# A change to a kernel

A Trainium2 kernel in raw Bass. Each change is traced through the code before it is run; then its result is given, and at the end why.

## The inputs

From the reference program:

~~~python
D_MODEL = 1024
BATCH = 1
SEQ = 512
DEPTH = 1
GRID_W = 64
CTX_LEN = 256
N_DIR = 2
N_MOD = 6
NORM_EPS = 1e-6
RWKV_HEAD = 64
RWKV_HEADS = 8
D_RWKV = RWKV_HEADS * RWKV_HEAD
LORA_W = 64
LORA_A = 64
LORA_G = 128
RWKV_COLS = 3 * D_RWKV + LORA_W + LORA_A + LORA_G
GN_EPS = 64e-5
MLSTM_HEADS = 4
MLSTM_DQK = 64
MLSTM_DV = 128
D_MLSTM_QK = MLSTM_HEADS * MLSTM_DQK
D_MLSTM = MLSTM_HEADS * MLSTM_DV
MLSTM_CHUNK = 64
IN_SIZES = (RWKV_COLS, 2 * D_MLSTM_QK, D_MLSTM, N_DIR * MLSTM_HEADS, N_DIR * MLSTM_HEADS, D_MLSTM, D_MODEL, D_MODEL)
IN_COLS = RWKV_COLS + 2 * D_MLSTM_QK + 2 * D_MLSTM + 2 * N_DIR * MLSTM_HEADS + 2 * D_MODEL
PEER_HEADS = 8
N_KEYS = 128
N_EXPERTS = N_KEYS * N_KEYS
PEER_TOPK = 16
PEER_QDIM = 256
KEY_DIM = PEER_QDIM // 2
PEER_BLOCK = 128
kernel_name = "hybrid_rwkv7_mlstm_peer_dit_layer"
~~~

The reference program's inputs, by name, type and shape:

~~~text
x: float32 [1, 512, 1024]
c: float32 [1, 1024]
ctx: float32 [1, 256, 1024]
c_ctx: float32 [1024]
ada_w: float32 [1, 1024, 6144]
ada_b: float32 [1, 6144]
norm1_g: float32 [1, 1024]
w_in: float32 [1, 1024, 5392]
rwkv_conv: float32 [1, 3, 1792]
rwkv_w0: float32 [1, 2, 512]
rwkv_w_up: float32 [1, 2, 64, 512]
rwkv_a0: float32 [1, 2, 512]
rwkv_a_up: float32 [1, 2, 64, 512]
rwkv_g_up: float32 [1, 128, 512]
rwkv_k_k: float32 [1, 512]
rwkv_k_a: float32 [1, 512]
rwkv_r_k: float32 [1, 512]
rwkv_ln_w: float32 [1, 512]
rwkv_ln_b: float32 [1, 512]
mlstm_conv: float32 [1, 3, 512]
mlstm_i_b: float32 [1, 2, 4]
mlstm_f_b: float32 [1, 2, 4]
mlstm_norm_g: float32 [1, 512]
w_branch_a: float32 [1, 512, 1024]
w_branch_b: float32 [1, 512, 1024]
w_out: float32 [1, 1024, 1024]
norm2_g: float32 [1, 1024]
peer_wq: float32 [1, 1024, 2048]
peer_keys: float32 [1, 8, 2, 128, 128]
peer_u: float32 [1, 16384, 1024]
peer_v: float32 [1, 16384, 1024]
final_g: float32 [1024]
~~~

## The kernel

This version passes the check below. Parts that the changes do not touch are left out, as marked.

~~~python
from contextlib import ExitStack
import numpy as np
import concourse.bass as bass
from concourse import mybir
F32 = mybir.dt.float32
F32R = mybir.dt.float32r
U32 = mybir.dt.uint32
ALU = mybir.AluOpType
ACT = mybir.ActivationFunctionType
AX = mybir.AxisListType
P = 128
D = 1024
# ... lines 13 to 22 left out
C = 64
# ... lines 24 to 27 left out
MC = 128
# ... lines 29 to 31 left out
class Count:
    def __init__(self, eng, sem):
        self.eng, self.sem, self.n = eng, sem, 0
    def __call__(self, ins):
        ins.then_inc(self.sem, 1)
        self.n += 1
        self.eng.wait_ge(self.sem, self.n)
class Steps:
    def __init__(self, sem, names):
        self.sem, self.names = sem, list(names)
    def start(self, eng):
        eng.sem_inc(self.sem, 1)
    def wait(self, eng, i, name):
        eng.wait_ge(self.sem, i * len(self.names) + (self.names.index(name) + 2))
    def wait_last(self, eng, i):
        eng.wait_ge(self.sem, i * len(self.names) + 1)
    def mark(self, ins):
        ins.then_inc(self.sem, 1)
def product(pe, out, wh, wl, xh, xl, first, last):
    pe.matmul(out, wh, xh, start=first, stop=False)
# ... lines 52 to 72 left out
class Modulation:
# ... lines 74 to 100 left out
    def turn(self, pe):
# ... lines 102 to 115 left out
def phase_modulation(nc, a, b, h_dram):
    with ExitStack() as ctx:
        sb = alloc(nc, ctx)
        def sem(name):
            return b.semaphore(nc, name)
# ... lines 121 to 149 left out
        def _(act):
# ... lines 151 to 160 left out
            for j in range(KT):
                act.wait_ge(scaled, 2 * j + 2)
                for s, (lo, hi) in enumerate(((0, TX), (TX, TX + TC))):
# ... lines 164 to 173 left out
        def _(pe):
# ... lines 175 to 183 left out
            mod.turn(pe)
        @block.vector
        def _(v):
# ... lines 187 to 192 left out
            link(v.reciprocal(rs[:], rs[:]))
# ... lines 194 to 197 left out
            for k in range(KT):
                for s, (src, lo, hi) in enumerate(((xx, 0, TX), (xc, TX, TX + TC))):
                    v.scalar_tensor_tensor(out=h[:, k, lo:hi], in0=src[:, k, :], scalar=scale[:, s, k:k + 1],
                                           in1=rs[:, lo:hi], op0=ALU.mult, op1=ALU.mult).then_inc(scaled, 1)
def phase_projection(nc, a, b):
    with ExitStack() as ctx:
        sb = alloc(nc, ctx)
        def sem(name):
            return b.semaphore(nc, name)
# ... lines 207 to 257 left out
        def _(act):
            act.wait_ge(small_in, 32)
            for k in range(2):
                act.sem_inc(taps[k], 1)
# ... lines 262 to 266 left out
            with act.Fori(0, n_r) as i:
                for k in range(2):
                    act.wait_ge(mm_done[k], i + 1)
                    t = i * 2 + k
                    act.activation(b.fX[:, bass.ds(t, 1), :], ps_x[k][:].unsqueeze(1), ACT.Copy,
                                   scale=cw[:, bass.ds(t, 1), 1]).then_inc(centre[k], 1)
                    act.activation(b.fC[:, bass.ds(t, 1), :], ps_c[k][:, 0:TC].unsqueeze(1), ACT.Copy,
                                   scale=cw[:, bass.ds(t, 1), 1]).then_inc(centre[k], 1)
# ... lines 275 to 286 left out
        def _(v):
            with v.Fori(0, n_r) as i:
                for k in range(2):
# ... lines 290 to 292 left out
                    o = b.fX[:, bass.ds(t, 1), :].rearrange("p o (r w) -> p (o r) w", w=GRID_W)
                    zc, oc = ps_c[k][:, 0:TC], b.fC[:, bass.ds(t, 1), :].rearrange("p o w -> p (o w)")
                    v.scalar_tensor_tensor(out=o[:, :, 1:], in0=z[:, :, :-1], scalar=cw[:, bass.ds(t, 1), 0],
                                           in1=o[:, :, 1:], op0=ALU.mult, op1=ALU.add)
                    v.scalar_tensor_tensor(out=oc[:, 1:], in0=zc[:, :-1], scalar=cw[:, bass.ds(t, 1), 0],
                                           in1=oc[:, 1:], op0=ALU.mult, op1=ALU.add).then_inc(one, 1)
                    v.wait_ge(one, i * 2 + k + 1)
                    v.scalar_tensor_tensor(out=o[:, :, :-1], in0=z[:, :, 1:], scalar=cw[:, bass.ds(t, 1), 2],
                                           in1=o[:, :, :-1], op0=ALU.mult, op1=ALU.add)
                    v.scalar_tensor_tensor(out=oc[:, :-1], in0=zc[:, 1:], scalar=cw[:, bass.ds(t, 1), 2],
# ... lines 303 to 319 left out
def phase_values(nc, a, b):
    with ExitStack() as ctx:
        sb = alloc(nc, ctx)
        def sem(name):
            return b.semaphore(nc, name)
# ... lines 325 to 369 left out
        def _(v):
            v.memset(b.vM[:, :, :, DV:], 1.0).then_inc(ones_col, 1)
            link = Count(v, dve)
            for s, (z, n) in enumerate(((b.qX, TX), (b.qC, TC))):
# ... lines 374 to 383 left out
def rwkv_masks():
    r = np.arange(C)
    out = np.zeros((C, 2, N_MASKS, C), np.float32)
    for z in range(2):
        first = (lambda s, t: s < t) if z == 0 else (lambda s, t: s > t)
        s_t = first(r[:, None], r[None, :])
# ... lines 390 to 397 left out
        for n, size in enumerate(LEVELS):
            out[:, z, M_OFF + n] = off(size) & t_s
    return np.concatenate([out, out], 0)
def phase_rwkv_features(nc, a, b, f, T, tag):
    nch = T // C
    with ExitStack() as ctx:
        sb = alloc(nc, ctx)
        def sem(name):
            return b.semaphore(nc, name + tag)
# ... lines 407 to 411 left out
        first = sb("w65_first" + tag, [P, nch, C + 1])
# ... lines 413 to 427 left out
        def _(act):
# ... lines 429 to 431 left out
            act.activation(tmp[:], b.kk[:, :, 0:T], ACT.Square).then_inc(sq_done, 1)
            for z in range(2):
                for c in range(PAIRS):
# ... lines 435 to 444 left out
                    act.activation(b.qa[:, z, c, 0:T], ps[2 * (n % 2) + 1][:, 0:T], ACT.Tanh,
# ... lines 446 to 465 left out
        def _(v):
# ... lines 467 to 471 left out
            for c in range(PAIRS):
                m = v.tensor_scalar(b.kk[:, c, 0:T], f[:, 4 + c, :], vecs[:, 4, c:c + 1], None, ALU.mult)
            m.then_inc(sq_in, 1)
            link(v.memset(first[:], 0.0))
            link(v.memset(first[:, :, 0:1], 1.0))
            for z in range(2):
# ... lines 478 to 482 left out
                for c in range(PAIRS):
                    v.wait_ge(dec_done, z * PAIRS + c + 1)
                    w = w65[:, c].rearrange("p n t -> p (n t)")
                    g = b.G[:, z, c, 0:nch * (C + 1)]
                    if z:
                        w, g = w[:, ::-1], g[:, ::-1]
                    v.tensor_tensor_scan(out=g, data0=w, data1=first[:].rearrange("p n t -> p (n t)"), initial=0.0,
# ... lines 490 to 496 left out
            link(v.reciprocal(tmp[:], tmp[:]))
            link(v.tensor_tensor(b.kk[:, :, 0:T], b.kk[:, :, 0:T], tmp[:], ALU.mult))
            for z in range(2):
                v.wait_ge(a_done, (z + 1) * PAIRS)
                qa, ke = b.qa[:, z, :, 0:T], b.ke[:, z, :, 0:T]
                link(v.tensor_scalar(qa, qa, 0.5, 0.5, ALU.mult, ALU.add))
                for c in range(PAIRS):
                    m = v.tensor_scalar(ke[:, c], qa[:, c], vecs[:, 5, c:c + 1], one_ka[:, c:c + 1], ALU.mult, ALU.add)
                link(m)
                link(v.tensor_tensor(ke, ke, f[:, 4:8, :], ALU.mult))
                link(v.tensor_tensor(qa, qa, b.kk[:, :, 0:T], ALU.mult))
def phase_rwkv_scan(nc, a, b, f, T, tag, need_out):
    nch = T // C
    with ExitStack() as ctx:
        sb = alloc(nc, ctx)
        def sem(name):
            return b.semaphore(nc, name + tag)
        def each(name, shape):
            return [sb(f"{name}{g}" + tag, shape) for g in range(2)]
        RW = 3 * C
        pr, ginv = each("pr", [P, PAIRS, RW]), each("ginv", [P, PAIRS, C])
        diagonal = {n: each(n, [P, PAIRS, P]) for n in ("pd", "qs", "ks", "vs", "lt", "mt", "qt", "kt", "ti", "td", "xd")}
        pd, qs, ks, vs, lt, mt, qt, kt, ti, td, xd = diagonal.values()
        at, bt, vv, ro = (each(n, [P, PAIRS, C]) for n in ("at", "bt", "vv", "ro"))
        rr, uu, st, tm = (each(n, [P, PAIRS, C]) for n in ("rr", "uu", "st", "tm"))
        psw = [[ctx.enter_context(nc.psum_tensor(f"ps_rs{g}{k}" + tag, [P, 2, 512], F32)) for k in range(2)]
# ... lines 523 to 529 stand in the diff
                                          if x + str(s) != f"ti{LEVELS[-1]}"] + ["s1", "s2"])
        act_names = ["lt", "qt", "kt", "ti", "v", "r", "u"] + ["out"] * need_out
        pe_s = [Steps(sem(f"rws_pe{g}"), pe_names) for g in range(2)]
# ... lines 533 to 542 stand in the diff
        def mask(g, m, shape):
            ap = b.masks[:, g, m, :]
            for _ in shape[1:-1]:
                ap = ap.unsqueeze(1)
            return ap.to_broadcast(shape)
        def wide(g, k, lo):
            return psw[g][k][:, :, 0:2 * RW].rearrange("p b (m x) -> p b m x", x=RW)[:, :, :, lo:lo + C]
        def quad(t):
            return t[:].rearrange("p (b m) x -> p b m x", b=2)
        def blocks(t):
            for h in range(2):
                part = slice(h * C, (h + 1) * C)
                yield part, t[part, :, part]
        def both_blocks(eng_op, t):
            for part, block_ in blocks(t):
                m = eng_op(part, block_)
            return m
        def flat(t):
            return t[:].rearrange("p m x -> p (m x)")
        def quad_part(ap):
            return ap.rearrange("p (b m) x -> p b m x", b=2)
        def in_chunks(eng, body):
            with eng.Fori(0, nch - 1) as i:
                body(i, True)
            body(nch - 1, False)
        @block.gpsimd
        def _(g_):
# ... lines 570 to 575 stand in the diff
            for g in range(2):
                act_s[g].start(act)
                act.activation(pr[g][:, :, 2 * C:], b.unit[:].unsqueeze(1).to_broadcast([P, PAIRS, C]),
                               ACT.Copy).then_inc(unit, 1)
            def values(n, g):
                copy_s[g].mark(both_blocks(lambda part, o: act.activation(
                    o, f[part, 8:12, bass.ds(start_of(n, g, C), C)], ACT.Copy), vs[g]))
            def keys(n, g):
                prep_s[g].wait(act, n, "rho" if need_out else "p")
                copy_s[g].mark(both_blocks(lambda part, o: act.activation(o, pr[g][part, :, 0:C], ACT.Copy), pd[g]))
                if need_out:
                    copy_s[g].mark(act.activation(ro[g][:], pr[g][:, :, C:2 * C], ACT.Copy))
            for g in range(2):
                copy_s[g].start(act)
                values(0, g)
                keys(0, g)
            def body(i, more):
                for g in range(2):
                    pe_s[g].wait(act, i, "Q")
                    dve_s[g].wait(act, i, "bt" if need_out else "tt_m")
                    act_s[g].mark(both_blocks(lambda part, o: act.activation(
                        quad_part(o), wide(g, 0, 0)[part], ACT.Copy), lt[g]))
                    act_s[g].mark(both_blocks(lambda part, o: act.activation(
                        quad_part(o), wide(g, 0, 2 * C)[part], ACT.Copy, scale=-1.0), qt[g]))
                for g in range(2):
                    pe_s[g].wait(act, i, "K")
                    dve_s[g].wait(act, i, "at" if need_out else "mt")
                    act_s[g].mark(both_blocks(lambda part, o: act.activation(
                        quad_part(o), wide(g, 1, 2 * C)[part], ACT.Copy), kt[g]))
                for g in range(2):
                    pe_s[g].wait(act, i, "T")
                    act_s[g].mark(act.activation(flat(ti[g]), psw[g][0][:, 0, :], ACT.Copy))
                    pe_s[g].wait(act, i, "V")
                    act_s[g].mark(act.activation(vv[g][:], psw[g][0][:, 1, 0:PAIRS * C].rearrange(
                        "p (m x) -> p m x", m=PAIRS), ACT.Copy))
                if more:
                    for g in range(2):
                        values(i + 1, g)
                for g in range(2):
                    pe_s[g].wait(act, i, "R")
                    act_s[g].mark(act.activation(rr[g][:], psw[g][0][:, 0, 0:PAIRS * C].rearrange(
                        "p (m x) -> p m x", m=PAIRS), ACT.Copy))
                for g in range(2):
                    pe_s[g].wait(act, i, "U")
                    act_s[g].mark(act.activation(uu[g][:], psw[g][1][:, 1, 0:PAIRS * C].rearrange(
                        "p (m x) -> p m x", m=PAIRS), ACT.Copy))
                if need_out:
                    for g in range(2):
                        pe_s[g].wait(act, i, "O")
                        act_s[g].mark(act.activation(b.rwo[:, g, :, bass.ds(start_of(i, g, C), C)],
                                                     psw[g][0][:, 0, 0:PAIRS * C].rearrange("p (m x) -> p m x", m=PAIRS),
                                                     ACT.Copy))
                if more:
                    for g in range(2):
                        keys(i + 1, g)
            in_chunks(act, body)
        @block.tensor
        def _(pe):
            for g in range(2):
                pe_s[g].start(pe)
# ... lines 636 to 638 left out
            def body(i, more):
                for k, (name, step, buf) in enumerate((("Q", "q", qs), ("K", "k", ks))):
                    for g in range(2):
                        if k == 0:
                            prep_s[g].wait(pe, i, prep_names[-1])
                            dve_s[g].wait_last(pe, i)
                            act_s[g].wait_last(pe, i)
                        pe.sem_inc(turn, 1)
                        for m in range(PAIRS):
                            mm = pe.matmul(psw[g][k][:, m // 2, (m % 2) * RW:(m % 2 + 1) * RW],
                                           buf[g][:, m, :], pr[g][:, m, :], start=True, stop=True)
                        pe_s[g].mark(mm)
                for g in range(2):
                    dve_s[g].wait(pe, i, "bt" if need_out else "td")
                    act_s[g].wait(pe, i, "qt")
                    copy_s[g].wait(pe, i, "vs")
                    pe.sem_inc(turn, 1)
# ... lines 656 to 658 left out
                    pe_s[g].mark(mm)
# ... lines 660 to 662 left out
                    pe_s[g].mark(mm)
                for n, s in enumerate(LEVELS):
                    for g in range(2):
# ... lines 666 to 669 left out
                        pe.sem_inc(turn, 1)
# ... lines 671 to 673 left out
                        pe_s[g].mark(mm)
                    for g in range(2):
# ... lines 676 to 678 left out
                        pe.sem_inc(turn, 1)
                        if s != LEVELS[-1]:
# ... lines 681 to 683 left out
                            pe_s[g].mark(mm)
# ... lines 685 to 687 left out
                        pe_s[g].mark(mm)
                for g in range(2):
                    act_s[g].wait(pe, i, "v")
                    copy_s[g].wait(pe, i, copy_names[-1])
                    pe.sem_inc(turn, 1)
# ... lines 693 to 696 left out
                    pe_s[g].mark(mm)
                for g in range(2):
                    dve_s[g].wait(pe, i, f"td{LEVELS[-1]}")
                    act_s[g].wait(pe, i, "r")
                    pe.sem_inc(turn, 1)
# ... lines 702 to 704 left out
                    pe_s[g].mark(mm)
                for g in range(2):
                    act_s[g].wait(pe, i, "u")
                    pe.sem_inc(turn, 1)
                    if need_out:
# ... lines 710 to 714 left out
                        pe_s[g].mark(mm)
                    for m in range(PAIRS):
                        o = psw[g][1][:, 1, m * C:(m + 1) * C]
                        pe.matmul(o, kt[g][:, m, :], vv[g][:, m, :], start=True, stop=False)
                        mm = pe.matmul(o, qt[g][:, m, :], uu[g][:, m, :], start=False, stop=True)
                    pe_s[g].mark(mm)
            in_chunks(pe, body)
        @block.vector
        def _(v):
            v.wait_ge(zeroed, 2 * len(diagonal))
            for g in range(2):
                dve_s[g].start(v)
                if not need_out:
                    v.memset(pr[g][:, :, C:2 * C], 0.0).then_inc(state_in, 1)
                    v.memset(st[g][:], 0.0).then_inc(state_in, 1)
                else:
                    v.tensor_copy(st[g][:], b.state[:, g]).then_inc(state_in, 1)
# ... lines 732 to 758 stand in the diff
                for g in range(2):
                    pe_s[g].wait(v, i, "Q")
                    dve_s[g].mark(v.tensor_tensor(quad(tm[g]), wide(g, 0, 0), mask(g, M_NEG1_ST, four), ALU.mult))
                    dve_s[g].wait(v, i, "tt_m")
                    dve_s[g].mark(both_blocks(lambda part, o: v.tensor_tensor(
                        o, tm[g][part], b.unit[part].unsqueeze(1).to_broadcast([C, PAIRS, C]), ALU.add), td[g]))
                    if need_out:
                        dve_s[g].mark(v.tensor_tensor(quad(bt[g]), wide(g, 0, C), mask(g, M_NEG_INCL, four), ALU.mult))
                for g in range(2):
                    pe_s[g].wait(v, i, "K")
                    dve_s[g].mark(both_blocks(lambda part, o: v.tensor_tensor(
                        quad_part(o), wide(g, 1, 0)[part], mask(g, M_STRICT, four)[part], ALU.mult), mt[g]))
                    if need_out:
                        dve_s[g].mark(v.tensor_tensor(quad(at[g]), wide(g, 1, C), mask(g, M_INCL, four), ALU.mult))
                for n, s in enumerate(LEVELS):
                    for g in range(2):
                        pe_s[g].wait(v, i, f"X{s}")
                        dve_s[g].mark(v.tensor_tensor(
                            xd[g][:].rearrange("p m (h x) -> p (m h) x", x=C),
                            psw[g][0][:, 1, :].rearrange("p (m x) -> p m x", x=C), mask(g, M_OFF + n, [P, 2 * PAIRS, C]),
                            ALU.mult))
                    for g in range(2):
                        if s != LEVELS[-1]:
                            pe_s[g].wait(v, i, f"Y{s}")
# ... lines 783 to 794 stand in the diff
                        "p (m x) -> p m x", m=PAIRS), st[g][:], ALU.add))
                    dve_s[g].wait(v, i, "s1")
                    dve_s[g].mark(v.tensor_tensor(
                        st[g][:], tm[g][:],
                        b.G[:, g, :, bass.ds(start_of(i, g, C + 1, C * (1 - g)), 1)].to_broadcast(small), ALU.mult))
            in_chunks(v, body)
            if not need_out:
                for g in range(2):
                    dve_s[g].wait_last(v, nch)
                    v.tensor_copy(b.state[:, g], st[g][:]).then_inc(state_in, 1)
def phase_rwkv_output(nc, a, b):
    f = b.fX
    with ExitStack() as ctx:
        sb = alloc(nc, ctx)
        def sem(name):
            return b.semaphore(nc, name)
# ... lines 811 to 827 left out
        def _(act):
            act.activation(gd[:], f[:, 13, :], ACT.Tanh, scale=0.5).then_inc(tanh_done, 1)
            for n, (z, c) in enumerate(units):
                act.wait_ge(centred, n + 1)
                act.activation(sq[:, z, c], b.rwo[:, z, c], ACT.Square).then_inc(squared, 1)
            for n, (z, c) in enumerate(units):
# ... lines 834 to 836 left out
        def _(pe):
            for n, (z, c) in enumerate(units):
# ... lines 839 to 841 left out
            for n, (z, c) in enumerate(units):
# ... lines 843 to 859 left out
        def _(v):
            link = Count(v, dve)
            for n, (z, c) in enumerate(units):
# ... lines 863 to 865 left out
            link(v.tensor_tensor(bonus[:], b.ke[:, 0], b.ke[:, 1], ALU.add))
# ... lines 867 to 874 left out
            link(v.reciprocal(sq[:], sq[:]))
# ... lines 876 to 895 left out
def phase_mlstm_gates(nc, a, b):
    T = TX + TC
    NCH = T // MC
    with ExitStack() as ctx:
        sb = alloc(nc, ctx)
        def sem(name):
            return b.semaphore(nc, name)
# ... lines 903 to 946 left out
        def _(v):
            link = Count(v, dve)
            for lo, hi, rev in ((0, 32, False), (32, GROWS, True)):
                for dst, src in (((0, TC), (TX, T)), ((TC, T), (0, TX))):
                    s = b.gates[lo:hi, :, src[0]:src[1]]
# ... lines 952 to 979 left out
            for lo, hi in ((0, 32), (32, GROWS)):
                for k in range(5):
                    src = chunks(rows[lo:hi, k])
                    dst = (b.g_rows[lo:hi, k] if k < 3 else b.g_turn[lo:hi, k - 3])
                    m_ = v.tensor_copy(chunks(dst), src[:, :, ::-1] if lo else src)
# ... lines 985 to 990 left out
        def _(pe):
# ... lines 992 to 1001 left out
            mod.turn(pe)
def phase_mlstm(nc, a, b, q, T, v0, n0, tag, need_out):
    nch = T // MC
    with ExitStack() as ctx:
        sb = alloc(nc, ctx)
        def sem(name):
            return b.semaphore(nc, name + tag)
# ... lines 1009 to 1013 left out
        qa = sb("mqa" + tag, [P, 2, MC])
# ... lines 1015 to 1017 left out
        def pipelined(first, second):
            names = []
            for u in range(UNITS + 1):
                if u < UNITS:
                    names += [f"{x}{u}" for x in first]
# ... lines 1023 to 1025 left out
        pool_names = [x for z in range(2) for x in [f"k{z}0", f"k{z}1"] + [f"q{z}"] * need_out + [f"v{z}"]]
        pe_names = pipelined(["S"], ["N"])
        if need_out:
            act_names = pipelined(["kt", "e"], ["ab"])
            dve_names = []
            for u in range(UNITS + 1):
                dve_names += [f"m{u}", f"qa{u}"] * (u < UNITS)
# ... lines 1033 to 1037 left out
        pool_s, pe_s, act_s, dve_s = (Steps(sem(n), names) for n, names in (
            ("mls_pool", pool_names), ("mls_pe", pe_names), ("mls_act", act_names), ("mls_dve", dve_names)))
        zeroed, state_in = sem("mls_zero"), sem("mls_state")
        block = ctx.enter_context(nc.Block())
        units = [(u, u // MH, u % MH) for u in range(UNITS)]
        def start_of(i, z):
            return i * MC if z == 0 else i * (-MC) + (nch - 1) * MC
# ... lines 1045 to 1047 left out
        def _(g):
            pool_s.start(g)
            g.memset(kz[:], 0.0).then_inc(zeroed, 1)
            g.wait_ge(zeroed, 1)
            with g.Fori(0, nch) as i:
                pe_s.wait_last(g, i)
                dve_s.wait_last(g, i)
                for z in range(2):
                    t0 = start_of(i, z)
                    for par in range(2):
                        lo = par * DQK
                        pool_s.mark(g.tensor_copy(kz[lo:lo + DQK, z, par::2, :], q[lo:lo + DQK, 2:4, bass.ds(t0, MC)]))
                        pool_s.wait(g, i, f"k{z}{par}")
                    if need_out:
                        pool_s.mark(g.tensor_copy(qc[:, z], q[:, 0:2, bass.ds(t0, MC)]))
                    pool_s.mark(g.tensor_copy(vc[:, z], b.vM[:, bass.ds(chunk_of(i, z) + v0, 1), :, :].rearrange(
# ... lines 1064 to 1066 left out
        def _(pe):
            pe_s.start(pe)
            with pe.Fori(0, nch) as i:
                for u, z, h in units + [(UNITS, 0, 0)]:
                    k = u % 2
                    if u < UNITS:
# ... lines 1073 to 1076 left out
                        rows = b.g_rows[:, 1 - need_out:(3 if need_out else 2), bass.ds(i * MC + n0 * MC, MC)]
                        if need_out:
                            pe.matmul(ps_s[k][:, 0:MC], kz[:, z, h, :], qc[:, z, h // 2, :], start=True, stop=True)
                        pe.transpose(ps_s[k][:, MC:2 * MC], kz[:, z, h, :], b.ident[:])
                        pe_s.mark(pe.matmul(ps_b[k][:, (0 if need_out else MC):(3 if need_out else 2) * MC],
                                            b.select[:, u, :], rows, start=True, stop=True))
                    if u:
                        w, zw, hw = units[u - 1]
                        k = w % 2
                        if need_out:
                            dve_s.wait(pe, i, f"P{w}")
                            pe.matmul(ps_n[k][:, 0:MC], vc[:, zw, hw, 0:DV], pw[:, k], start=True, stop=False)
                            pe.matmul(ps_n[k][:, 0:MC], b.mC[:, w, 0:DV], qa[:, k], start=False, stop=True)
                            pe.matmul(ps_n[k][:, MC:2 * MC], b.ones[:], pw[:, k], start=True, stop=False)
                            pe.matmul(ps_n[k][:, MC:2 * MC], b.mC[:, w, DV:DV + 1].to_broadcast([P, P]), qa[:, k],
                                      start=False, stop=True)
                        act_s.wait(pe, i, f"kt{w}")
                        pe_s.mark(pe.matmul(ps_c[k][:, 0:DV + 1], ktw[:, k], vc[:, zw, hw, :], start=True, stop=True))
        @block.scalar
        def _(act):
            act_s.start(act)
            with act.Fori(0, nch) as i:
                for u, z, h in units + [(UNITS, 0, 0)]:
                    k = u % 2
                    if u < UNITS:
                        pe_s.wait(act, i, f"S{u}")
                        row = h + 32 * z
                        act_s.mark(act.activation(ktw[:, k], ps_s[k][:, MC:2 * MC], ACT.Copy,
                                                  scale=b.g_cols[:, bass.ds(i + n0, 1), COL_W, row]))
                        if need_out:
                            dve_s.wait(act, i, f"m{u}")
                            act_s.mark(act.activation(pw[:, k], pw[:, k], ACT.Exp))
                    if u and need_out:
                        k = (u - 1) % 2
                        pe_s.wait(act, i, f"N{u - 1}")
                        act_s.mark(act.activation(ab[:, k], ps_n[k][:, MC:2 * MC], ACT.Abs))
        @block.vector
        def _(v):
            dve_s.start(v)
            if not need_out:
                v.memset(b.mC[:], 0.0).then_inc(state_in, 1)
                v.wait_ge(state_in, 1)
            with v.Fori(0, nch) as i:
                for u, z, h in units + [(UNITS, 0, 0)]:
                    k = u % 2
                    if u < UNITS and need_out:
                        row = h + 32 * z
                        pe_s.wait(v, i, f"S{u}")
                        dve_s.mark(v.scalar_tensor_tensor(out=pw[:, k], in0=ps_b[k][:, 0:MC],
                                                          scalar=b.g_cols[:, bass.ds(i + n0, 1), COL_C, row],
                                                          in1=b.m_mask[:, z], op0=ALU.add, op1=ALU.min))
                        dve_s.mark(v.tensor_tensor(qa[:, k], ps_b[k][:, MC:2 * MC], qc[:, z, h // 2, :], ALU.mult))
                    if u:
                        w, zw, hw = units[u - 1]
                        kw = w % 2
                        pe_s.wait(v, i, f"N{w}")
                        end = MC + (MC - 1 if zw == 0 else 0)
                        if need_out:
# ... lines 1135 to 1137 left out
                            dve_s.mark(v.reciprocal(ab[:, kw], ab[:, kw]))
                            dve_s.wait(v, i, f"rc{w}")
                            dve_s.mark(v.tensor_tensor(b.mh[:, zw, hw, bass.ds(start_of(i, zw), MC)],
# ... lines 1141 to 1144 left out
                    if u < UNITS and need_out:
                        act_s.wait(v, i, f"e{u}")
                        dve_s.mark(v.tensor_tensor(pw[:, k], ps_s[k][:, 0:MC], pw[:, k], ALU.mult))
def phase_mlstm_output(nc, a, b):
    with ExitStack() as ctx:
        sb = alloc(nc, ctx)
        def sem(name):
            return b.semaphore(nc, name)
# ... lines 1153 to 1162 left out
        def _(act):
            for z, h in units:
                act.activation(sq[:, z, h], b.mh[:, z, h], ACT.Square).then_inc(squared, 1)
            for n, (z, h) in enumerate(units):
# ... lines 1167 to 1169 left out
        def _(pe):
            for n, (z, h) in enumerate(units):
# ... lines 1172 to 1174 left out
        def _(v):
# ... lines 1176 to 1178 left out
            link(v.reciprocal(sq[:], sq[:]))
# ... lines 1180 to 1185 left out
def phase_merge(nc, a, b, h_dram):
    with ExitStack() as ctx:
        sb = alloc(nc, ctx)
        def sem(name):
            return b.semaphore(nc, name)
# ... lines 1191 to 1235 left out
        def _(pe):
# ... lines 1237 to 1243 left out
            with pe.Fori(0, half) as i:
                for k in range(2):
# ... lines 1246 to 1251 left out
                    for n, y in enumerate((b.ya, b.yb)):
# ... lines 1253 to 1291 left out
        def _(v):
            link = Count(v, dve)
            for k in range(2):
                v.sem_inc(m_used[k], 1)
                v.sem_inc(x_done[k], 1)
# ... lines 1297 to 1304 left out
            with v.Fori(0, half) as i:
                for k in range(2):
# ... lines 1307 to 1312 left out
                    v.tensor_tensor(merged[:, bass.ds(i * 2 + k, 1), :], sg[:, 2 * k:2 * k + 1], sg[:, 2 * k + 1:2 * k + 2],
                                    ALU.add).then_inc(m_used[k], 1)
            v.wait_ge(x_in, 16)
            with v.Fori(0, half) as i:
                for k in range(2):
                    v.wait_ge(w_mm[k], i + 1)
                    t = i * 2 + k
                    v.scalar_tensor_tensor(out=b.x1[:, bass.ds(t, 1), :], in0=ps[4 * k][:].unsqueeze(1),
                                           scalar=gt[:, bass.ds(t, 1)], in1=x[:, bass.ds(t, 1), :],
# ... lines 1322 to 1328 left out
            link(v.reciprocal(rs[:], rs[:]))
# ... lines 1330 to 1338 left out
def phase_route(nc, a, b):
    with ExitStack() as ctx:
        sb = alloc(nc, ctx)
        def sem(name):
            return b.semaphore(nc, name)
# ... lines 1344 to 1374 left out
        dve_s = Steps(sem("rt_dve"), [f"{x}{hh}" for names in groups for hh in range(2) for x in names])
        pool_s = Steps(sem("rt_pool"), ["pick0", "pick1"])
        turn, turn_g = sem("rt_turn"), sem("rt_turn_pool")
# ... lines 1378 to 1389 left out
        def _(g):
# ... lines 1391 to 1394 left out
            def choices(i, hh):
                dve_s.wait(g, i, f"eq{hh}")
                g.sem_inc(turn_g, 1)
# ... lines 1398 to 1412 left out
        def _(pe):
            pe.wait_ge(keys_in, 16)
            with pe.Fori(0, PH) as i:
# ... lines 1416 to 1422 left out
                for k in range(2):
                    pe.wait_ge(q_out[k], i + 2)
                    pe.wait_ge(s_out[k], i + 1)
                    for t in range(TT):
                        mm = pe.matmul(ps_s[k][:, t, :], qT[:, k, t * P:(t + 1) * P],
                                       keys[:, bass.ds(i * 2 + k, 1), :].rearrange("p o n -> p (o n)"),
# ... lines 1429 to 1431 left out
        def _(act):
            for k in range(2):
                act.sem_inc(q_out[k], 1)
                act.sem_inc(s_out[k], 1)
# ... lines 1436 to 1449 left out
        def _(v):
            dve_s.start(v)
            v.wait_ge(iota_in, 16)
            for hh in range(2):
                v.sem_inc(s_free[hh], 1)
            both = [(t, p) for t in range(TT) for p in range(2)]
            def when(i, name, gate=None):
                dve_s.wait(v, i, name)
                v.sem_inc(turn if gate is None else gate, 1)
            with v.Fori(0, PH // 2) as i:
                for hh in range(2):
                    for k in range(2):
                        v.wait_ge(s_out[k], i * 2 + (hh + 2))
                        v.sem_inc(turn, 1)
# ... lines 1464 to 1530 left out
                for hh in range(2):
                    pool_s.wait(v, i, f"pick{hh}")
                    v.sem_inc(turn, 1)
# ... lines 1534 to 1541 left out
def phase_slots(nc, a, b):
    N = TT * PH
    with ExitStack() as ctx:
        sb = alloc(nc, ctx)
        def sem(name):
            return b.semaphore(nc, name)
# ... lines 1548 to 1550 left out
        sub_done, exp_done, dve, src_done, turned, out = (
            sem(f"sl_{n}") for n in ("sub", "exp", "dve", "src", "turned", "out"))
# ... lines 1553 to 1579 left out
def phase_weights(nc, a, b, w_dram):
# ... lines 1581 to 1583 left out
    with ExitStack() as ctx:
        sb = alloc(nc, ctx)
        def sem(name):
            return b.semaphore(nc, name)
# ... lines 1588 to 1590 left out
        cur = sb("w_token", [P, 2, 2])
# ... lines 1592 to 1595 left out
        built_p, fetched, turn = sem("w_built_pool"), sem("w_fetched"), sem("w_turn")
# ... lines 1597 to 1601 left out
        def _(sp):
            sp.dma_start(iota[:], a["iota"]).then_inc(small_in, 16)
            for half in range(2):
                sp.sem_inc(stored[half], 16)
# ... lines 1606 to 1619 left out
        def _(v):
            v.wait_ge(small_in, 16)
            def body(o, half, g, s, n):
                v.wait_ge(mm[s], n + 1)
                t = o * (2 * HALF) + g * (2 * SUB) + (half * HALF + s * SUB)
                for k in range(SUB - 1):
                    v.tensor_scalar(oi[:, s, k], iota[:], b.slots[:, 0, bass.ds(t + k, 1)],
                                    b.slots[:, 2, bass.ds(t + k, 1)], ALU.is_equal, ALU.mult)
                v.tensor_tensor(oj[:, s], iota[:].unsqueeze(1).to_broadcast([P, SUB, NK]),
                                b.slots[:, 1, bass.ds(t, SUB)].unsqueeze(2).to_broadcast([P, SUB, NK]),
                                ALU.is_equal).then_inc(built[s], 1)
            tokens(v, body)
        @block.gpsimd
        def _(g_):
            g_.wait_ge(small_in, 16)
            g_.sem_inc(built_p, 2)
            def body(o, half, g, s, n):
                t = o * (2 * HALF) + g * (2 * SUB) + (half * HALF + s * SUB + SUB - 1)
                g_.wait_ge(built_p, n * 2 + (s + 1))
                g_.sem_inc(turn, 1)
                g_.tensor_copy(cur[:, s], b.slots[:, 0::2, bass.ds(t, 1)].rearrange("p k o -> p (k o)")).then_inc(fetched, 1)
                g_.wait_ge(fetched, n * 2 + (s + 1))
                g_.wait_ge(mm[s], n + 1)
                g_.sem_inc(turn, 1)
                g_.tensor_scalar(oi[:, s, SUB - 1], iota[:], cur[:, s, 0:1], cur[:, s, 1:2],
                                 ALU.is_equal, ALU.mult).then_inc(built_p, 1)
            tokens(g_, body)
        @block.tensor
        def _(pe):
            for s in range(2):
                pe.sem_inc(mm[s], 1)
            def body(o, half, g, s, n):
                pe.wait_ge(built[s], n + 1)
                pe.wait_ge(built_p, n * 2 + (s + 3))
                pe.wait_ge(evac[s], n + 1)
                for k in range(SUB):
                    m = pe.matmul(ps[s][:, k, :], oi[:, s, k], oj[:, s, k], start=True, stop=True)
                m.then_inc(mm[s], 1)
            tokens(pe, body)
        @block.scalar
        def _(act):
            for s in range(2):
                act.sem_inc(evac[s], 1)
            def body(o, half, g, s, n):
                act.wait_ge(mm[s], n + 2)
                act.wait_ge(stored[half], o * 16 + 16)
                act.activation(wb[:, half, :, bass.ds(g * (2 * SUB) + s * SUB, SUB)].rearrange("p j t -> p t j"),
                               ps[s][:], ACT.Copy).then_inc(evac[s], 1)
            tokens(act, body)
def phase_experts(nc, a, b, w_dram):
    G = 4
# ... lines 1671 to 1673 left out
    with ExitStack() as ctx:
        sb = alloc(nc, ctx)
        def sem(name):
            return b.semaphore(nc, name)
# ... lines 1678 to 1686 left out
        w_in = [sem(f"ex_w_in{g}") for g in range(G)]
        u_hi, u_lo, v_hi, v_lo, a_mm, gelu, gated, g_hi, g_lo, y_mm, y_add, zeroed = (sem(f"ex_{n}") for n in (
# ... lines 1689 to 1697 left out
        def _(sp):
            def load_u(i, g, wait=True):
                if wait:
                    sp.wait_ge(u_lo, i * G + (g - RAW + 1))
                sp.dma_start(u_raw[:, g % RAW], j_tile(a["uT"], i, g)).then_inc(u_in[g % RAW], 16)
            def load_vw(i, first=False):
                for g in range(G):
                    if not first:
                        sp.wait_ge(gated, i * G + (g - G + 1))
                    sp.dma_start(wr[:, g], j_tile(w_dram, i, g)).then_inc(w_in[g], 16)
                for g in range(G):
                    if not first or g >= RAW:
                        sp.wait_ge(v_lo, i * G + (g - RAW + 1))
# ... lines 1711 to 1719 left out
        def _(act):
# ... lines 1721 to 1725 left out
            def body(i, more):
                for g in range(G):
                    act.wait_ge(a_mm, i * G + (g + 1))
                    act.activation(ga[:, g], ps_a[g][:], ACT.Gelu).then_inc(gelu, 1)
                    act.wait_ge(v_in[g % RAW], (i * half + (g // RAW + 1)) * 16)
                    act.activation(vh[:, g], v_raw[:, g % RAW], ACT.Copy).then_inc(v_hi, 1)
                    act.wait_ge(gated, i * G + (g + 1))
                    act.activation(gh[:, g], ga[:, g], ACT.Copy).then_inc(g_hi, 1)
                if more:
                    for g in range(G):
                        split_u(i + 1, g)
            in_rounds(act, body)
        @block.vector
        def _(v):
            def split_u(i, g):
                v.wait_ge(u_hi, i * G + (g + 1))
# ... lines 1742 to 1744 left out
            v.memset(b.acc[:], 0.0).then_inc(zeroed, 1)
            v.wait_ge(zeroed, 1)
            v.sem_inc(y_add, KT)
            def body(i, more):
                for g in range(G):
                    v.wait_ge(w_in[g], i * 16 + 16)
                    v.wait_ge(gelu, i * G + (g + 1))
                    v.tensor_tensor(ga[:, g], ga[:, g], wr[:, g], ALU.mult).then_inc(gated, 1)
                    v.wait_ge(v_hi, i * G + (g + 1))
                    v.tensor_tensor(vl[:, g], v_raw[:, g % RAW], vh[:, g], ALU.subtract).then_inc(v_lo, 1)
                    v.wait_ge(g_hi, i * G + (g + 1))
                    v.tensor_tensor(gl[:, g], ga[:, g], gh[:, g], ALU.subtract).then_inc(g_lo, 1)
                for m in range(KT):
                    v.wait_ge(y_mm, i * KT + (m + 1))
                    v.wait_ge(y_add, i * KT + (m + 1))
                    v.tensor_tensor(b.acc[:, m], b.acc[:, m], ps_y[m % 4][:], ALU.add).then_inc(y_add, 1)
                    if more and m % 2:
                        split_u(i + 1, m // 2)
            in_rounds(v, body)
        @block.tensor
        def _(pe):
            def body(i, more):
                for g in range(G):
                    pe.wait_ge(u_lo, i * G + (g + 1))
                    for j in range(KT):
                        w = slice(j * P, (j + 1) * P)
                        mm = product(pe, ps_a[g][:], uh[:, g, w], ul[:, g, w], b.h2h[:, j, :], b.h2l[:, j, :],
                                     j == 0, j == KT - 1)
                    mm.then_inc(a_mm, 1)
                for m0 in range(0, KT, 4):
                    for gs in ((0, 1, 2), (3,)) if m0 == 0 else ((0, 1, 2, 3),):
                        for m in range(m0, m0 + 4):
                            if gs[0] == 0:
                                pe.wait_ge(y_add, i * KT + (m + 5))
                            for g in gs:
                                if m == 0 or g == 3:
                                    pe.wait_ge(g_lo, i * G + (g + 1))
                                w = slice(m * P, (m + 1) * P)
                                mm = product(pe, ps_y[m % 4][:], vh[:, g, w], vl[:, g, w], gh[:, g], gl[:, g],
                                             g == 0, g == G - 1)
                            if gs[-1] == G - 1:
                                mm.then_inc(y_mm, 1)
# ... lines 1787 to 1790 left out
        def sem(name):
            return b.semaphore(nc, name)
# ... lines 1793 to 1994 left out
~~~

## The check

Each version is built for the chip and then run in the instruction-level simulator with its race detector on. The run must end, and the outputs must be finite and agree with the reference within bounds. A version can fail by a data race, a semaphore race, a deadlock, NaN or inf, wrong values, a read of memory that it has not written, or a refusal by the build. The simulator fills memory that was never written with NaN and refuses most reads of bytes that still belong to an earlier tile.

## Change 1, to the kernel above

~~~diff
--- before.py
+++ after.py
@@ -523,7 +523,7 @@
                for g in range(2)]
         pe_names = ["Q", "K", "T", "V"] + [x + str(s) for s in LEVELS for x in ("X", "Y", "YT")
                                            if x + str(s) != f"Y{LEVELS[-1]}"] + ["R", "U"] + ["O"] * need_out + ["S"]
-        prep_names = ["gi", "p", "q", "k"] + ["rho"] * need_out
+        prep_names = ["p"] + ["rho"] * need_out + ["q0", "q1", "k0", "k1"]
         copy_names = ["vs", "pd"] + ["ro"] * need_out
         dve_names = (["tt_m", "td"] + ["bt"] * need_out + ["mt"]
                      + ["at"] * need_out + [x + str(s) for s in LEVELS for x in ("x", "ti", "td")
@@ -533,10 +533,11 @@
         dve_s = [Steps(sem(f"rws_dve{g}"), dve_names) for g in range(2)]
         act_s = [Steps(sem(f"rws_act{g}"), act_names) for g in range(2)]
         prep_s = [Steps(sem(f"rws_prep{g}"), prep_names) for g in range(2)]
+        gi_s = [Steps(sem(f"rws_gi{g}"), ["gi"]) for g in range(2)]
         copy_s = [Steps(sem(f"rws_copy{g}"), copy_names) for g in range(2)]
         unit, state_in = sem("rws_unit"), sem("rws_state")
         zeroed = sem("rws_zeroed")
-        turn = sem("rws_turn")
+        turn, turn_g = sem("rws_turn"), sem("rws_turn_pool")
         block = ctx.enter_context(nc.Block())
         def start_of(i, g, stride, base=0):
             return i * stride + base if g == 0 else i * (-stride) + ((nch - 1) * stride + base)
@@ -570,6 +571,39 @@
             for pair in diagonal.values():
                 for t in pair:
                     g_.memset(t[:], 0.0).then_inc(zeroed, 1)
+            g_.wait_ge(zeroed, 2 * len(diagonal))
+            def prepare(n, g, first=False):
+                t0 = start_of(n, g, C)
+                cur = b.G[:, g, :, bass.ds(start_of(n, g, C + 1, 1 - g), C)]
+                prev = b.G[:, g, :, bass.ds(start_of(n, g, C + 1, g), C)]
+                def step(ins, name):
+                    prep_s[g].mark(ins)
+                    prep_s[g].wait(g_, n, name)
+                if not first:
+                    pe_s[g].wait(g_, n + (-1), "K")
+                    copy_s[g].wait(g_, n + (-1), copy_names[-1])
+                gi_s[g].wait(g_, n, "gi")
+                g_.sem_inc(turn_g, 1)
+                step(g_.tensor_tensor(pr[g][:, :, 0:C], b.kk[:, :, bass.ds(t0, C)], prev, ALU.mult), "p")
+                g_.sem_inc(turn_g, 1)
+                if need_out:
+                    step(g_.tensor_tensor(pr[g][:, :, C:2 * C], f[:, 0:4, bass.ds(t0, C)], cur, ALU.mult), "rho")
+                    g_.sem_inc(turn_g, 1)
+                for name, to, src in (("q", qs[g], b.qa), ("k", ks[g], b.ke)):
+                    for h, (part, o) in enumerate(blocks(to)):
+                        step(g_.tensor_tensor(o, src[part, g, :, bass.ds(t0, C)], ginv[g][part], ALU.mult),
+                             f"{name}{h}")
+                        g_.sem_inc(turn_g, 1)
+            if not need_out:
+                g_.wait_ge(state_in, 2)
+            for g in range(2):
+                prep_s[g].start(g_)
+                prepare(0, g, first=True)
+            def body(i, more):
+                if more:
+                    for g in range(2):
+                        prepare(i + 1, g)
+            in_chunks(g_, body)
         @block.scalar
         def _(act):
             act.wait_ge(zeroed, 2 * len(diagonal))
@@ -732,27 +766,12 @@
             v.wait_ge(state_in, 2 if need_out else 4)
             small = [P, PAIRS, C]
             four = [P, 2, 2, C]
-            def prepare(i, g, what):
-                t0 = start_of(i, g, C)
-                cur = b.G[:, g, :, bass.ds(start_of(i, g, C + 1, 1 - g), C)]
-                prev = b.G[:, g, :, bass.ds(start_of(i, g, C + 1, g), C)]
-                if what == "gi":
-                    m = v.reciprocal(ginv[g][:], cur)
-                elif what == "p":
-                    m = v.tensor_tensor(pr[g][:, :, 0:C], b.kk[:, :, bass.ds(t0, C)], prev, ALU.mult)
-                elif what == "rho":
-                    m = v.tensor_tensor(pr[g][:, :, C:2 * C], f[:, 0:4, bass.ds(t0, C)], cur, ALU.mult)
-                else:
-                    prep_s[g].wait(v, i, "gi")
-                    to, src = (qs[g], b.qa) if what == "q" else (ks[g], b.ke)
-                    m = both_blocks(lambda part, o: v.tensor_tensor(
-                        o, src[part, g, :, bass.ds(t0, C)], ginv[g][part], ALU.mult), to)
-                prep_s[g].mark(m)
-            share = [[("gi", 0)], [("gi", 1), ("p", 0)], [("p", 1), ("q", 0)], [("q", 1), ("k", 0)], [("k", 1)]]
+            def inverse(n, g):
+                prep_s[g].wait_last(v, n)
+                gi_s[g].mark(v.reciprocal(ginv[g][:], b.G[:, g, :, bass.ds(start_of(n, g, C + 1, 1 - g), C)]))
             for g in range(2):
-                prep_s[g].start(v)
-                for what in prep_names:
-                    prepare(0, g, what)
+                gi_s[g].start(v)
+                inverse(0, g)
             def body(i, more):
                 for g in range(2):
                     dve_s[g].wait_last(v, i)
@@ -783,12 +802,8 @@
                             dve_s[g].mark(v.tensor_tensor(flat(ti[g]), flat(ti[g]), psw[g][1][:, 0, :], ALU.subtract))
                         pe_s[g].wait(v, i, f"YT{s}")
                         dve_s[g].mark(v.tensor_tensor(flat(td[g]), flat(td[g]), psw[g][1][:, 1, :], ALU.subtract))
-                    if more:
-                        for what, g in share[n]:
-                            prepare(i + 1, g, what)
-                if more and need_out:
-                    for g in range(2):
-                        prepare(i + 1, g, "rho")
+                    if more and n < 2:
+                        inverse(i + 1, n)
                 for g in range(2):
                     pe_s[g].wait(v, i, "S")
                     dve_s[g].mark(v.tensor_tensor(tm[g][:], psw[g][1][:, 1, 0:PAIRS * C].rearrange(
~~~

### Trace

1. Hunks in order.
   - `prep_names` becomes p, (rho), q0, q1, k0, k1: 6 names with output, 5 without.
   - A new one-name `gi_s[g]` and a new semaphore `turn_g` appear.
   - The gpsimd block gains a wait on `zeroed`, a `prepare`, a wait on `state_in`, starts of `prep_s`, and a chunk loop. It writes `pr`, `qs`, `ks` and reads `ginv`, `b.G`, `b.kk`, `f`, `b.qa`, `b.ke`.
   - The vector block loses `prepare` and `share` and gains `inverse`, which writes `ginv`.
   - The vector body calls `inverse(i + 1, n)` at levels 0 and 1.

2. Do the `prep_s` counts match the marks? With output, start gives 1, then p=2, rho=3, q0=4, q1=5, k0=6, k1=7. `wait(0,"p")` asks 0*6+0+2=2 and `wait(0,"k1")` asks 5+2=7. Without output, p=2, q0=3, up to k1=6, and k1 asks 4+2=6. `blocks(to)` yields exactly two blocks, h=0 and 1, one mark each. Chunk 1 starts from 7 (or 6), and p asks 6+2=8 (or 7). The counts agree on all trips.

3. Do old consumers still name the right step? Scalar `keys` waits "rho" (3) or "p" (2), just what it copies: `pr` columns 0:C, and C:2C when `need_out`. Tensor waits `prep_names[-1]`, now k1, which stands behind every other prep write because each step is waited for on Pool before the next. No printed reader asks for "q", "k" or "gi" on `prep_s` any more.

4. `gi_s`: start 1, the first `inverse` marks 2, and Pool waits 0+2=2. For n=1 Pool waits 3, marked at level 0 (g=0) or level 1 (g=1) of chunk 0. For the last chunk, nch-1, the mark comes from trip nch-2 and Pool asks (nch-1)+2. Marks made: 1+nch. These are equal.

5. Can the start-up deadlock? Pool: wait `zeroed` 22, its own memsets, so met. Without output it then waits `state_in` 2; Vector issues four memset increments after `zeroed`, none of which needs Pool's prepare. Pool starts `prep_s[0]` and waits gi[0]. Vector starts gi[0] and `inverse(0,0)` waits prep[0]>=1, met. Vector then waits prep[1]>=1, which Pool raises only after `prepare(0,0)`. That needs only gi[0], already marked. Then gi[1] comes. No cycle. With output, Vector's `state_in` wait of 2 is met by its two copies.

6. Steady state, i to i+1. Pool asks PE "K" of i, `copy_s` last of i, and gi of i+1. Copy last for chunk 0 with output asks 2+2=4: start, vs, pd, ro give 4. Without output it asks 3: start, vs, pd. Vector at level 0 waits prep >= (i+1)*6+1, all of chunk i, which PE's "Q" of i already needed. Scalar reaches `keys(i + 1)` last in its body, and Pool's write for i+1 waits only on earlier scalar marks. Pool takes g=0 before g=1; g=1 needs gi from level 1, which does not depend on Pool's g=0 prepare of i+1. No cycle. In the final `body(nch-1, False)` Pool and `inverse` do nothing.

7. Is `ginv` overwritten while Pool reads it? `prep_s[g].wait_last(v, n)` requires k1 of chunk n-1, the last reader. The reverse, Pool reading before the reciprocal lands, is closed by `gi_s[g].wait(g_, n, "gi")`.

8. Are `pr`, `qs`, `ks` overwritten too early? Pool now writes them after K, and earlier than Vector did. Printed readers are the Q and K matmuls and scalar's copies to `pd` and `ro`. The K mark sits on the last K matmul; the Trainium skill's tensor page says matmuls start and complete in program order, so it also covers Q. The copies are covered by `copy_names[-1]`, ScalarE being strict FIFO. Later operands R and O have copies `pd`, `ro` with their own wait. Matmul lines 656 to 714 are partly left out; a later read of `qs` or `pr` 0:2C there cannot be settled, though the purpose of `pd` and `ro` speaks against it.

9. Without output, who orders the zero fill of `pr` C:2C against PE? Pool's wait at 2 covers only g=0's memsets. Vector, however, waits `state_in` 4 before any reciprocal, Pool waits gi, and PE waits k1. The chain covers both g, and Pool itself does not write C:2C there. Are the increments past 2 a semaphore race? All come from one in-order engine and the count only rises; the closing increments on `state_in` follow a long chain through Pool's prep marks. Nothing else can meet that wait.

10. Pool against its own memsets of `qs` and `ks`: the Trainium skill's GPSIMD page warns that consecutive Pool instructions do not order the cores. `g_.wait_ge(zeroed, 2 * len(diagonal))` stands between, and every `step` waits on its own completion.

11. Operand legality: all Pool operands are SBUF, no PSUM; inputs and output of each half start at the same partition, 0 or 64. Shapes [64,4,64] and [128,4,64] match what Vector used. `ginv[g][part]` is unchanged. The offsets `cur` and `prev` keep bases 1-g and g. `turn_g` is raised by Pool only and waited on nowhere printed.

12. Removed waits: Vector's `prep_s.wait(..., "gi")` guarded only its own products, now on Pool behind `gi_s`. Vector's remaining reads never relied on it. The change adds three more semaphores per scan, and the total is not printed.

13. Weighing: no fault was found. The riskiest new access is Pool's early overwrite of `pr`, `qs` and `ks` for chunk i+1, closed by `pe_s[g].wait(g_, n + (-1), "K")` with `copy_s[g].wait(g_, n + (-1), copy_names[-1])`. What remains is the hidden matmul lines and hidden semaphore limits. The forecast is that the version will pass.

Verdict before the run: it passes the check (chance of passing: 87 in 100).

### Result

The version passed the check.

## Why change 1 passed

A near version deadlocked:

~~~text
DeadlockException: Deadlock detected!
simulate(): machine quiescent with 10 timeline(s) still parked — deadlock:
  The program has branches, so an instruction said to be still to come may never run.
  Core 0: PE is stuck at I-7761 (FusedRegOps, just before kernel.py:648): rws_prep0_c (Sem198) is 5 and must be >= 9. Everything found on this core that adds to it has run; DVE I-3214 (TensorTensor, kernel.py:748) is the last in program order.
  Core 0: ACT is stuck at I-2571 (Activation, kernel.py:585): rws_prep0_c (Sem198) is 5 and must be >= 7. Everything found on this core that adds to it has run; DVE I-3214 (TensorTensor, kernel.py:748) is the last in program order.
[cut]
~~~

From that version to this one (the hunks that bear on the fault; 3 others are left out):

~~~diff
--- before.py
+++ after.py
@@ -733,25 +767,10 @@
             small = [P, PAIRS, C]
             four = [P, 2, 2, C]
-            def prepare(i, g, what):
-                t0 = start_of(i, g, C)
-                cur = b.G[:, g, :, bass.ds(start_of(i, g, C + 1, 1 - g), C)]
-                prev = b.G[:, g, :, bass.ds(start_of(i, g, C + 1, g), C)]
-                if what == "gi":
-                    m = v.reciprocal(ginv[g][:], cur)
-                elif what == "p":
-                    m = v.tensor_tensor(pr[g][:, :, 0:C], b.kk[:, :, bass.ds(t0, C)], prev, ALU.mult)
-                elif what == "rho":
-                    m = v.tensor_tensor(pr[g][:, :, C:2 * C], f[:, 0:4, bass.ds(t0, C)], cur, ALU.mult)
-                else:
-                    prep_s[g].wait(v, i, "gi")
-                    to, src = (qs[g], b.qa) if what == "q" else (ks[g], b.ke)
-                    m = both_blocks(lambda part, o: v.tensor_tensor(
-                        o, src[part, g, :, bass.ds(t0, C)], ginv[g][part], ALU.mult), to)
-                prep_s[g].mark(m)
-            share = [(["gi"], []), (["p"], ["gi"]), (["q"], ["p"]), (["k"], ["q"]), ([], ["k"])]
+            def inverse(n, g):
+                prep_s[g].wait_last(v, n)
+                gi_s[g].mark(v.reciprocal(ginv[g][:], b.G[:, g, :, bass.ds(start_of(n, g, C + 1, 1 - g), C)]))
             for g in range(2):
-                prep_s[g].start(v)
-                for what in prep_names:
-                    prepare(0, g, what)
+                gi_s[g].start(v)
+                inverse(0, g)
             def body(i, more):
                 for g in range(2):
@@ -784,10 +803,6 @@
                         pe_s[g].wait(v, i, f"YT{s}")
                         dve_s[g].mark(v.tensor_tensor(flat(td[g]), flat(td[g]), psw[g][1][:, 1, :], ALU.subtract))
-                    if more:
-                        for what in share[n][g]:
-                            prepare(i + 1, g, what)
-                if more and need_out:
-                    for g in range(2):
-                        prepare(i + 1, g, "rho")
+                    if more and n < 2:
+                        inverse(i + 1, n)
                 for g in range(2):
                     pe_s[g].wait(v, i, "S")
~~~

The easiest place to break was the call that prepares chunk i+1 inside the level loop. There, `if more` stands after `for g in range(2):` has ended, at that loop's own depth, so `g` still holds 1. The near version read this leftover in `for what in share[n][g]`. Only the g=1 lists ran (gi, p, q, k at levels 1 to 4), and group 0 never got its gi, p, q and k again.

The message fits. Without output the near version has four prep names, so start plus chunk 0 leaves `rws_prep0_c` at 1+4=5. PE needs k of chunk 1, 4+3+2=9, and ACT needs p, 4+1+2=7. Everything found that adds to the semaphore had run.

The passing version names the group itself: `inverse(i + 1, n)` under `n < 2` gives group 0 at level 0 and group 1 at level 1. Pool's `prepare(i + 1, g)` sits inside its own `for g` loop. Pool waits gi at n+2, and start plus one mark per chunk reaches nch+1 for the last chunk. The kernel before the change was protected by `for what, g in share[n]`, which rebinds `g`.

Pool's new early writes are held by its waits on "K" and `copy_names[-1]`, and `ginv` by `prep_s[g].wait_last(v, n)`. The deciding rule is Python scoping together with the `Steps` counts in the code; the message confirms the count.

The trace in hindsight. The forecast was right. Step 4 decided it: the gi mark comes "at level 0 (g=0) or level 1 (g=1)", so both groups get 1+nch. Steps 2 and 6 supply the matching prep and copy counts.

Recounted: 22 memsets; k1 at 7 with output and 6 without; copy waits at 4 and 3; three new semaphores.

Step 8 rests partly on left-out matmul lines and step 12 on an unprinted semaphore total. The pass settles both for the checker: the simulator reported no race there, and the build accepted the kernel. It does not prove the ordering on the chip.

To carry over. When per-group work is moved or rescheduled inside nested Python loops, check by indentation which loop binds the group index at each call, and count the marks of each group's semaphore separately through the next chunk.
